# A change to a kernel

A Trainium2 kernel in Tile for eight cores. Each change is traced through the code before it is run; then its result is given, and at the end why.

## The inputs

From the reference program:

~~~python
D_MODEL = 2048
BATCH = 1
SEQ = 512
DEPTH = 1
CHUNK = 64
EPS = 1e-6
MIN_FORGET = 1e-30
A_VAL = 128
A_KEY = 128
A_VW = D_MODEL // 2
A_HEADS = A_VW // A_VAL
A_KW = A_HEADS * A_KEY
B_WIDTH = D_MODEL // 2
B_WINDOWS = (2, 4, 8, 16)
B_GROUPS = len(B_WINDOWS)
B_GW = B_WIDTH // B_GROUPS
IN_SIZES = (A_KW, A_KW, A_VW, A_VW, B_WIDTH, B_WIDTH, D_MODEL, D_MODEL)
IN_COLS = sum(IN_SIZES)
IN_SPLITS = [int(v) for v in np.cumsum(IN_SIZES)[:-1]]
kernel_name = "hybrid_hgrn2_pool_gated_trunk"
_drawn_inputs = setup_float32
def setup_float32(seed: int = 0) -> dict:
    key = jax.random.key(0)
    ks = jax.random.split(key, 16)
    nrm = jax.random.normal
    f32 = jnp.float32
    return {
        "x": nrm(ks[0], (BATCH, SEQ, D_MODEL), f32),
        "c": nrm(ks[1], (BATCH, D_MODEL), f32),
        "w_ada": nrm(ks[2], (DEPTH, D_MODEL, 3 * D_MODEL), f32) * (0.5 * D_MODEL ** -0.5),
        "b_ada": nrm(ks[3], (DEPTH, 3 * D_MODEL), f32) * 0.02,
        "norm_pre": 1.0 + 0.1 * nrm(ks[4], (DEPTH, D_MODEL), f32),
        "norm_post": 1.0 + 0.1 * nrm(ks[5], (DEPTH, D_MODEL), f32),
        "w_in": nrm(ks[6], (DEPTH, D_MODEL, IN_COLS), f32) * D_MODEL ** -0.5,
        "lower_bounds": nrm(ks[7], (DEPTH, A_KW), f32),
        "hgrn_norm": 1.0 + 0.1 * nrm(ks[8], (DEPTH, A_VW), f32),
        "pool_w": nrm(ks[9], (DEPTH, B_GROUPS, B_GW, B_GW), f32) * B_GW ** -0.5,
        "pool_scale": 1.0 + 0.1 * nrm(ks[10], (DEPTH, B_WIDTH), f32),
        "w_proj_a": nrm(ks[11], (DEPTH, A_VW, D_MODEL), f32) * A_VW ** -0.5,
        "w_proj_b": nrm(ks[12], (DEPTH, B_WIDTH, D_MODEL), f32) * B_WIDTH ** -0.5,
        "w_out": nrm(ks[13], (DEPTH, D_MODEL, D_MODEL), f32) * D_MODEL ** -0.5,
    }
def setup_float32(seed=0):
    import zlib
    import numpy as np
    out = dict(_drawn_inputs(seed))
    spreads = {}
    factors = {}
    for name, (base, spread) in spreads.items():
        noise = np.random.default_rng([zlib.crc32(name.encode()), seed]).standard_normal(out[name].shape)
        drawn = base * np.exp(spread * noise) if base else spread * noise
        out[name] = __import__('jax').numpy.asarray(drawn.astype(out[name].dtype))
    for name, factor in factors.items():
        out[name] = (out[name] * factor).astype(out[name].dtype)
    return out
def setup_inputs():
    return {k: jnp.asarray(v).astype(jnp.bfloat16) for k, v in setup_float32(0).items()}
~~~

## The kernel

This version passes the check below.

~~~python
import contextlib
import ml_dtypes
import numpy as np
import concourse.tile as tile
from concourse import bass, mybir
BF = mybir.dt.bfloat16
F32 = mybir.dt.float32
U16 = mybir.dt.uint16
A = mybir.AluOpType
AF = mybir.ActivationFunctionType
EPS = 1e-6
MIN_FORGET = 1e-30
GROUPS = [list(range(8))]
WINDOWS = (2, 4, 8, 16)
def input_shard_spec():
    return {}
def _constants():
    eye = np.eye(128, dtype=np.float32)
    s = np.arange(128)[:, None]
    t = np.arange(128)[None, :]
    def pairs(h):
        return ((s // (2 * h)) == (t // (2 * h))) & (s % (2 * h) < h) & (t % (2 * h) >= h)
    top = (s == t) | pairs(16) | pairs(32) | pairs(64)
    masks = [top, pairs(8), pairs(4), pairs(2), pairs(1)]
    cst = np.concatenate([eye] + [np.tile(m.astype(np.float32), (1, 4)) for m in masks], axis=1)
    bands = []
    for w in WINDOWS:
        d = t - s
        same = ((d >= 0) & (d < w)) / float(w) - eye
        first = ((d >= 0) & (d < w)) / np.minimum(t + 1, w).astype(np.float32) - eye
        prev = (d + 128 < w) / float(w)
        bands.append(np.concatenate([same, prev, first], axis=1))
    return cst.astype(ml_dtypes.bfloat16), np.stack(bands).astype(ml_dtypes.bfloat16)
def kernel(tc: tile.TileContext, ins: dict, outs: list) -> None:
    nc = tc.nc
    V, S, G, T = nc.vector, nc.scalar, nc.gpsimd, nc.tensor
    pid = nc.partition_id()
    out = outs[0][0]
    cst_np, band_np = _constants()
    cst_d = nc.inline_tensor(cst_np, name="cst")
    band_d = nc.inline_tensor(band_np, name="band")
    with (
        tc.sbuf_pool(name="sb", bufs=1) as sb,
        tc.sbuf_pool(name="wk", bufs=2) as wk,
        tc.psum_pool(name="acc", bufs=4) as acc,
        tc.psum_pool(name="aux", bufs=4) as aux,
        tc.manual_schedule(engines={mybir.EngineType.PE, mybir.EngineType.Activation, mybir.EngineType.DVE, mybir.EngineType.Pool}),
    ):
        def st(shape, dt, name, tag=None):
            return sb.tile(shape, dt, name=name, tag=tag or name)
        w_ada = ins["w_ada"][0].rearrange("(k p) n -> p k n", p=128)
        w_in = ins["w_in"][0].rearrange("(k p) n -> p k n", p=128)
        xv = ins["x"][0].rearrange("(a p) n -> p a n", p=128)
        b_ada = ins["b_ada"][0]
        ld = nc.sync.dma_start
        ld_small = nc.gpsimd.dma_start
        rows = st([42, 128], BF, "rows")
        V.memset(rows[:], 0.0)
        warm = st([128, 2], F32, "warm")
        V.memset(warm[:], 0.0)
        S.activation(warm[:, 1:2], warm[:, 0:1], AF.Sigmoid)
        cst = st([128, 128 + 5 * 512], BF, "cst")
        x_sb = st([128, 4, 2048], BF, "x_sb", "big_a")
        x_own = st([128, 4, 256], BF, "x_own")
        wsc = st([128, 16, 256], BF, "wsc")
        wsh = st([128, 16, 256], BF, "wsh")
        wg0 = st([128, 16, 256], BF, "wg0")
        wg1 = st([128, 16, 256], BF, "wg1")
        wfq = st([128, 2, 16, 128], BF, "wfq", "big_b")
        wv = st([128, 2, 16, 128], BF, "wv", "big_f")
        wz = st([128, 2, 16, 128], BF, "wz", "big_c")
        ssall = st([128, 8, 4], F32, "ssall")
        scall = st([128, 8, 2], F32, "scall")
        shall = st([128, 8, 2], F32, "shall")
        front = contextlib.ExitStack()
        cc = front.enter_context(tc.collective(replica_groups=GROUPS, shared_outs=[ssall[:], scall[:], shall[:]], sems=3))
        def after(ins, *a, **kw):
            d = ld(*a, **kw)
            tc.add_manual_dep(d.ins, ins.ins.name, mybir.DependencyInfo(mybir.DependencyClass.Sync, mybir.DependencyReason.DATA), reason="load order")
        def gate_cols_src(seg, ks):
            return w_in[:, ks, bass.ds(pid * 256 + seg, 256)]
        def ada_src(seg, ks):
            return w_ada[:, ks, bass.ds(pid * 256 + seg, 256)]
        K4 = [slice(4 * j, 4 * j + 4) for j in range(4)]
        ld(out=cst[:, 0:128], in_=cst_d[:, 0:128])
        ld(out=x_sb[:, 0, :], in_=xv[:, 0, :])
        ld(out=x_own[:], in_=xv[:, :, bass.ds(pid * 256, 256)])
        ld(out=x_sb[:, 1, :], in_=xv[:, 1, :])
        for j in range(2):
            ld(out=wsc[:, K4[j], :], in_=ada_src(2048, K4[j]))
        ld_small(out=rows[0:16, :], in_=ins["c"][0].rearrange("(k p) -> k p", p=128))
        ld_small(out=rows[16:32, :], in_=ins["norm_pre"][0].rearrange("(k p) -> k p", p=128))
        for j in (1, 0, 2):
            ld_small(out=rows[32 + 2 * j:34 + 2 * j, :], in_=b_ada[bass.ds(pid * 256 + 2048 * j, 256)].rearrange("(k p) -> k p", p=128))
        ld_small(out=rows[38:40, :], in_=ins["norm_post"][0][bass.ds(pid * 256, 256)].rearrange("(k p) -> k p", p=128))
        ld_small(out=rows[40:41, :], in_=ins["hgrn_norm"][0:1, bass.ds(pid * 128, 128)])
        ld_small(out=rows[41:42, :], in_=ins["pool_scale"][0:1, bass.ds(pid * 128, 128)])
        ident = cst[:, 0:128]
        def mask(m):
            return cst[:, 128 + 512 * m:128 + 512 * (m + 1)]
        wmt = st([128, 512], BF, "wmt")
        V.memset(wmt[:], 0.0)
        mhalf = st([128, 4], F32, "mhalf")
        V.memset(mhalf[:], -0.5)
        ones1 = st([128, 1], BF, "ones1")
        V.memset(ones1[:], 1.0)
        onesb = st([128, 128], BF, "onesb")
        V.memset(onesb[:], 1.0)
        onesf = st([128, 128], F32, "onesf")
        V.memset(onesf[:], 1.0)
        epst = st([128, 1], F32, "epst")
        V.memset(epst[:], EPS)
        Ssuf = st([128, 512], F32, "Ssuf")
        V.memset(Ssuf[:], 1.0)
        def warm_up(n):
            pw_ = acc.tile([128, 512], F32, name="p", tag="acc")
            for _ in range(n):
                T.matmul(pw_[:], wmt[:, 0:128], wmt[:], start=True, stop=True)
        warm_up(8)
        ssx = st([128, 4], F32, "ssx")
        sqj = st([128, 256], F32, "sqj")
        sqk = st([128, 256], F32, "sqk")
        for a in range(4):
            if a % 2 == 0:
                S.activation(sqj[:], x_own[:, a, :], AF.Square, accum_out=ssx[:, a:a + 1])
            else:
                V.tensor_tensor_reduce(out=sqk[:], in0=x_own[:, a, :], in1=x_own[:, a, :], scale=1.0, scalar=0.0,
                                       op0=A.mult, op1=A.add, accum_out=ssx[:, a:a + 1])
        prow = aux.tile([128, 1024], BF, name="prow", tag="aux")
        T.transpose(prow[:, 0:32], rows[0:32, :], ident[0:32, 0:32])
        cols = st([128, 42], F32, "cols")
        col_ins = V.tensor_copy(cols[:, 0:32], prow[:, 0:32])
        csig = st([128, 16], F32, "csig")
        S.activation(csig[:], cols[:, 0:16], AF.Sigmoid)
        cact = st([128, 16], BF, "cact")
        V.tensor_tensor(out=cact[:], in0=cols[:, 0:16], in1=csig[:], op=A.mult)
        warm_up(18)
        S.activation(warm[:, 1:2], warm[:, 0:1], AF.Sqrt)
        for j in range(2, 4):
            after(col_ins, out=wsc[:, K4[j], :], in_=ada_src(2048, K4[j]))
        for j in range(3):
            ld(out=wg0[:, K4[j], :], in_=gate_cols_src(6144, K4[j]))
        hT = st([128, 16 * 512], BF, "hT", "big_e")[:, 0:8192].rearrange("p (k f) -> p k f", k=16)
        def mod_cols(w, b, name):
            pm_ = aux.tile([128, 512], F32, name="pm_", tag="aux")
            for k in range(16):
                for j in range(2):
                    T.matmul(pm_[:, j:j + 1], w[:, k, j * 128:(j + 1) * 128], cact[:, k:k + 1],
                             start=(k == 0 and j == 0), stop=(k == 15), skip_group_check=True)
            m_ = st([128, 2], F32, name)
            return m_, V.tensor_tensor(out=m_[:], in0=pm_[:, 0:2], in1=cols[:, b:b + 2], op=A.add)
        sg = [None] * 4
        if True:
            def fsend(n_, dst, src):
                inc = cc.remote_dma_broadcast_einops(dst, src, remote_sem=cc.sems[n_], repeat="R p f -> S p R f")
                cc.wait_inc(cc.sems[n_], inc, acquire=[dst])
            fsend(0, ssall[:], ssx[:])
            rx = st([128, 12], F32, "rx")
            dgx = st([128, 4, 128], BF, "dgx")
            V.tensor_reduce(out=rx[:, 0:4], in_=ssall[:].rearrange("p r a -> p a r"), axis=mybir.AxisListType.X, op=A.add)
            S.activation(rx[:, 4:8], rx[:, 0:4], AF.Sqrt, bias=epst[:], scale=1.0 / 2048)
            V.reciprocal(rx[:, 8:12], rx[:, 4:8])
            for a in range(4):
                V.tensor_scalar(dgx[:, a, :], ident, rx[:, 8 + a:9 + a], None, op0=A.mult)
            def x_group(a, kg):
                pt = (aux if kg % 2 else acc).tile([128, 4, 128], F32, name="pt", tag="aux" if kg % 2 else "acc")
                for kk in range(4):
                    k = kg * 4 + kk
                    T.matmul(pt[:, kk, :], x_sb[:, a, k * 128:(k + 1) * 128], dgx[:, a, :], start=True, stop=True)
                return pt, hT[:, kg * 4:kg * 4 + 4, a * 128:(a + 1) * 128]
            for a in range(2):
                for kg in range(4):
                    pt, dst = x_group(a, kg)
                    if kg % 2 == 0:
                        V.tensor_copy(dst, pt[:])
                    else:
                        S.copy(dst, pt[:])
                if a == 0:
                    prow = aux.tile([128, 1024], BF, name="prow", tag="aux")
                    T.transpose(prow[:, 0:42], rows[:], ident[0:42, 0:42])
                    V.tensor_copy(cols[:, 32:42], prow[:, 32:42])
                    mscale, mod_ins = mod_cols(wsc, 34, "mscale")
                    fsend(1, scall[:], mscale[:])
            warm_up(4)
            after(mod_ins, out=wg0[:, K4[3], :], in_=gate_cols_src(6144, K4[3]))
            for i in range(2, 4):
                after(mod_ins, out=x_sb[:, i, :], in_=xv[:, i, :])
            for kh in (slice(0, 8), slice(8, 16)):
                after(mod_ins, out=wsh[:, kh, :], in_=ada_src(0, kh))
            for j in range(4):
                after(mod_ins, out=wfq[:, 0, K4[j], :], in_=w_in[:, K4[j], bass.ds(pid * 128 + 1024, 128)])
            smod = st([128, 8, 2], F32, "smod")
            V.scalar_tensor_tensor(out=smod[:], in0=scall[:], scalar=1.0,
                                   in1=cols[:, 16:32].rearrange("p (r j) -> p r j", j=2), op0=A.add, op1=A.mult)
            smk = smod[:].rearrange("p r j -> p (r j)")
            for k in range(16):
                hk = hT[:, k, 0:256]
                if k % 4 == 3:
                    S.activation(hk, hk, AF.Identity, scale=smk[:, k:k + 1])
                else:
                    V.tensor_scalar(hk, hk, smk[:, k:k + 1], None, op0=A.mult)
            pg = [acc.tile([128, 512], F32, name="p", tag="acc") for _ in range(2)]
            def gate_part(j, t0, t1):
                for k in range(16):
                    T.matmul(pg[j][:, t0:t1], wg0[:, k, j * 128:(j + 1) * 128], hT[:, k, t0:t1], start=(k == 0), stop=(k == 15))
            def x_late(a):
                for kg in range(4):
                    pt, dst = x_group(a, kg)
                    if kg < 3:
                        V.tensor_tensor(out=dst, in0=pt[:], in1=smk[:, kg * 4:kg * 4 + 4].unsqueeze(2).broadcast_to([128, 4, 128]), op=A.mult)
                    else:
                        for kk in range(4):
                            S.activation(dst[:, kk, :], pt[:, kk, :], AF.Identity, scale=smk[:, kg * 4 + kk:kg * 4 + kk + 1])
            gate_part(0, 0, 256)
            x_late(2)
            gate_part(1, 0, 256)
            x_late(3)
            gate_part(0, 256, 384)
            gate_part(1, 256, 384)
            mshift, shift_ins = mod_cols(wsh, 32, "mshift")
            fsend(2, shall[:], mshift[:])
            gate_part(0, 384, 512)
            S.activation(warm[:, 1:2], warm[:, 0:1], AF.Sigmoid)
            gate_part(1, 384, 512)
            shb = st([128, 16], BF, "shb")
            V.tensor_copy(shb[:], shall[:].rearrange("p r j -> p (r j)"))
            pgb = aux.tile([128, 512], F32, name="pgb", tag="aux")
            for j in range(2):
                for k in range(16):
                    T.matmul(pgb[:, j:j + 1], wg0[:, k, j * 128:(j + 1) * 128], shb[:, k:k + 1],
                             start=(k == 0 and j == 0), stop=(k == 15), skip_group_check=True)
            gbias = st([128, 2], F32, "gbias")
            for k in range(16):
                V.tensor_scalar(hT[:, k, :], hT[:, k, :], shall[:, k // 2, k % 2:k % 2 + 1], None, op0=A.add)
            V.tensor_copy(gbias[:], pgb[:, 0:2])
            for j in range(2):
                sg[j] = st([128, 512], BF, f"sgate{j}")
                S.activation(sg[j][:], pg[j][:], AF.Sigmoid, bias=gbias[:, j:j + 1])
        front.close()
        def late(*a, **kw):
            after(shift_ins, *a, **kw)
        for kh in (slice(0, 8), slice(8, 16)):
            late(out=wfq[:, 1, kh, :], in_=w_in[:, kh, bass.ds(pid * 128, 128)])
        late(out=wv[:, 1, :, :], in_=w_in[:, :, bass.ds(pid * 128 + 4096, 128)])
        late(out=wv[:, 0, :, :], in_=w_in[:, :, bass.ds(pid * 128 + 2048, 128)])
        grp = pid // 2
        band = st([128, 384], BF, "band")
        late(out=band[:], in_=band_d[bass.ds(grp, 1), :, :].rearrange("a p n -> p (a n)"))
        late(out=wz[:, 0, :, :], in_=w_in[:, :, bass.ds(pid * 128 + 5120, 128)])
        late(out=cst[:, 128:], in_=cst_d[:, 128:])
        pw = st([128, 2, 128], BF, "pw")
        pool_w = ins["pool_w"][0].rearrange("g c d -> (g c) d")
        for a in range(2):
            late(out=pw[:, a, :], in_=pool_w[bass.ds(grp * 256 + a * 128, 128), bass.ds((pid % 2) * 128, 128)])
        late(out=wz[:, 1, :, :], in_=w_in[:, :, bass.ds(pid * 128 + 3072, 128)])
        late(out=wg1[:], in_=w_in[:, :, bass.ds(pid * 256 + 8192, 256)])
        wpa = st([128, 8, 256], BF, "wpa")
        wpb = st([128, 8, 256], BF, "wpb")
        wo = st([128, 16, 256], BF, "wo", "big_f")
        wgate = st([128, 16, 256], BF, "wgate", "big_b")
        ya = st([128, 512], BF, "ya")
        yb = st([128, 512], BF, "yb")
        y_all = st([128, 2, 8, 512], BF, "y_all", "big_a")
        ya_all = y_all[:, 0]
        yb_all = y_all[:, 1]
        pool_all = st([128, 8, 512], BF, "pool_all")
        def proj_cols(w, off=0):
            p = acc.tile([128, 512], F32, name="p", tag="acc")
            for k in range(16):
                T.matmul(p[:], w[:, k, off:off + 128], hT[:, k, :], start=(k == 0), stop=(k == 15))
            return p
        with tc.collective(replica_groups=GROUPS, shared_outs=[pool_all[:], y_all[:]], sems=3) as ycc:
            def send(n_, dst, src):
                inc = ycc.remote_dma_broadcast_einops(dst, src, remote_sem=ycc.sems[n_], repeat="R p f -> S p R f")
                ycc.wait_inc(ycc.sems[n_], inc, acquire=[dst])
            pf = proj_cols(wfq[:, 0])
            sf = st([128, 512], F32, "sf")
            kk_ = st([128, 512], F32, "kk_")
            S.activation(sf[:], pf[:], AF.Sigmoid)
            S.activation(kk_[:], pf[:], AF.Sigmoid, scale=-1.0)
            F = st([128, 512], F32, "F")
            P = st([128, 512], F32, "P")
            V.tensor_scalar(F[:], sf[:], MIN_FORGET, None, op0=A.max)
            V.tensor_scalar(P[:], sf[:], MIN_FORGET, None, op0=A.max)
            tots = [F]
            for lv in range(7):
                tv = tots[-1][:].rearrange("p (b two) -> p b two", two=2)
                ntot = st([128, 256 >> lv], F32, f"tot{lv}")
                V.tensor_tensor(out=ntot[:], in0=tv[:, :, 0], in1=tv[:, :, 1], op=A.mult)
                tots.append(ntot)
            pq = proj_cols(wfq[:, 1])
            sq = wk.tile([128, 512], F32, name="sq", tag="sg")
            S.activation(sq[:], pq[:], AF.Sigmoid)
            q = st([128, 512], F32, "q")
            V.tensor_tensor(out=q[:], in0=pq[:], in1=sq[:], op=A.mult)
            vt = st([128, 2, 4, 128], BF, "vt")
            for w_ in (1, 0):
                p = acc.tile([128, 512], F32, name="p", tag="acc")
                for i in range(4):
                    for k in range(16):
                        T.matmul(p[:, i * 128:(i + 1) * 128], hT[:, k, i * 128:(i + 1) * 128], wv[:, w_, k, :], start=(k == 0), stop=(k == 15))
                S.copy(vt[:, w_], p[:].rearrange("p (i f) -> p i f", i=4))
            QK = []
            for lv in range(7):
                h = 1 << lv
                nb = 512 // (2 * h)
                def v4(t):
                    return t[:].rearrange("p (b two h) -> p b two h", two=2, h=h)
                qk = st([128, 512], BF, f"qk{lv}")
                QK.append(qk)
                tv = tots[lv][:].rearrange("p (b two) -> p b two", two=2)
                G.tensor_tensor(out=v4(qk)[:, :, 0, :], in0=v4(kk_)[:, :, 0, :], in1=v4(Ssuf)[:, :, 0, :], op=A.mult)
                V.tensor_tensor(out=v4(qk)[:, :, 1, :], in0=v4(q)[:, :, 1, :], in1=v4(P)[:, :, 1, :], op=A.mult)
                G.tensor_tensor(out=v4(Ssuf)[:, :, 0, :], in0=v4(Ssuf)[:, :, 0, :],
                                in1=tv[:, :, 1:2].broadcast_to([128, nb, h]), op=A.mult)
                V.tensor_tensor(out=v4(P)[:, :, 1, :], in0=v4(P)[:, :, 1, :],
                                in1=tv[:, :, 0:1].broadcast_to([128, nb, h]), op=A.mult)
            tot = tots[7]
            qP = st([128, 512], BF, "qP")
            kS = st([128, 512], BF, "kS")
            qb = st([128, 512], BF, "qb")
            kb = st([128, 512], BF, "kb")
            V.tensor_copy(qb[:], q[:])
            S.copy(kb[:], kk_[:])
            V.tensor_tensor(out=qP[:], in0=q[:], in1=P[:], op=A.mult)
            G.tensor_tensor(out=kS[:], in0=kk_[:], in1=Ssuf[:], op=A.mult)
            def silu_cols(off, name):
                p = proj_cols(wz[:, off])
                s_ = wk.tile([128, 512], F32, name="s_", tag="sg")
                S.activation(s_[:], p[:], AF.Sigmoid)
                z = st([128, 512], F32, name)
                V.tensor_tensor(out=z[:], in0=p[:], in1=s_[:], op=A.mult)
                return z
            def gate_cols(j, p=None, k0=0):
                p = p or acc.tile([128, 512], F32, name="p", tag="acc")
                for k in range(k0, 16):
                    T.matmul(p[:], wg1[:, k, (j - 2) * 128:(j - 1) * 128], hT[:, k, :], start=(k == 0), stop=(k == 15))
                sg[j] = st([128, 512], BF, f"sgate{j}")
                S.activation(sg[j][:], p[:], AF.Sigmoid)
            pooled = st([128, 512], BF, "pooled")
            pp = aux.tile([128, 512], F32, name="pp", tag="aux")
            for i in range(4):
                o_ = pp[:, i * 128:(i + 1) * 128]
                T.matmul(o_, vt[:, 1, i, :], band[:, 256:384] if i == 0 else band[:, 0:128], start=True, stop=(i == 0))
                if i:
                    T.matmul(o_, vt[:, 1, i - 1, :], band[:, 128:256], start=False, stop=True)
            pooled_ins = V.tensor_copy(pooled[:], pp[:])
            send(0, pool_all[:], pooled[:])
            after(pooled_ins, out=wpb[:], in_=ins["w_proj_b"][0].rearrange("(k p) n -> p k n", p=128)[:, :, bass.ds(pid * 256, 256)])
            after(pooled_ins, out=wpa[:], in_=ins["w_proj_a"][0].rearrange("(k p) n -> p k n", p=128)[:, :, bass.ds(pid * 256, 256)])
            after(pooled_ins, out=wo[:], in_=ins["w_out"][0].rearrange("(k p) n -> p k n", p=128)[:, :, bass.ds(pid * 256, 256)])
            after(pooled_ins, out=wgate[:], in_=w_ada[:, :, bass.ds(pid * 256 + 4096, 256)])
            zb = silu_cols(0, "zb")
            pk = aux.tile([128, 1024], BF, name="pk", tag="aux")
            for c in range(3):
                T.transpose(pk[:, c * 128:(c + 1) * 128], kS[:, c * 128:(c + 1) * 128], ident)
            kST = st([128, 384], BF, "kST")
            S.copy(kST[:], pk[:, 0:384])
            sc = st([128, 512], BF, "sc")
            ps = aux.tile([128, 512], F32, name="ps", tag="aux")
            for c in range(4):
                b = c * 128
                T.matmul(ps[:, b:b + 128], kb[:, b:b + 128], qb[:, b:b + 128], start=True, stop=True)
                for lv in (4, 5, 6):
                    h = 1 << lv
                    for o in range(0, 128, 2 * h):
                        T.matmul(ps[o:o + h, b + o + h:b + o + 2 * h], QK[lv][:, b + o:b + o + h],
                                 QK[lv][:, b + o + h:b + o + 2 * h], start=True, stop=True, tile_position=(0, o))
            V.tensor_tensor(out=sc[:], in0=ps[:], in1=mask(0), op=A.mult)
            pu = acc.tile([128, 512], F32, name="p", tag="acc")
            for c in range(3):
                T.matmul(pu[:, c * 128:(c + 1) * 128], kST[:, c * 128:(c + 1) * 128], vt[:, 0, c, :], start=True, stop=True)
            for m, lv in ((1, 3), (2, 2), (3, 1), (4, 0)):
                ps = aux.tile([128, 512], F32, name="ps", tag="aux")
                for c in range(4):
                    b = c * 128
                    T.matmul(ps[:, b:b + 128], QK[lv][:, b:b + 128], QK[lv][:, b:b + 128], start=True, stop=True)
                V.copy_predicated(sc[:], mask(m).bitcast(U16), ps[:])
            state = st([128, 3, 128], F32, "state")
            stb = st([128, 3, 128], BF, "stb")
            V.tensor_copy(state[:, 0, :], pu[:, 0:128])
            for c in (1, 2):
                V.scalar_tensor_tensor(out=state[:, c, :], in0=state[:, c - 1, :], scalar=tot[:, c:c + 1],
                                       in1=pu[:, c * 128:(c + 1) * 128], op0=A.mult, op1=A.add)
            V.tensor_copy(stb[:], state[:])
            mine2 = st([128, 2, 512], BF, "mine2")
            V.tensor_copy(mine2[:], pool_all[:, bass.ds(grp * 2, 2), :])
            za = silu_cols(1, "za")
            po = aux.tile([128, 512], F32, name="po", tag="aux")
            for c in range(4):
                b = c * 128
                T.matmul(po[:, b:b + 128], vt[:, 0, c, :], sc[:, b:b + 128], start=True, stop=(c == 0))
                if c:
                    T.matmul(po[:, b:b + 128], stb[:, c - 1, :], qP[:, b:b + 128], start=False, stop=True)
            pm = aux.tile([128, 512], F32, name="pm", tag="aux")
            for a in range(2):
                T.matmul(pm[:], pw[:, a, :], mine2[:, a, :], start=(a == 0), stop=(a == 1))
            yb_ins = V.scalar_tensor_tensor(out=yb[:], in0=pm[:], scalar=cols[:, 41:42], in1=zb[:], op0=A.mult, op1=A.mult)
            send(1, yb_all, yb[:])
            pg2 = acc.tile([128, 512], F32, name="p", tag="acc")
            for k in range(5):
                T.matmul(pg2[:], wg1[:, k, 0:128], hT[:, k, :], start=(k == 0), stop=False)
            osq = st([128, 512], BF, "osq")
            S.activation(osq[:], po[:], AF.Square)
            zo = st([128, 512], F32, "zo")
            V.scalar_tensor_tensor(out=zo[:], in0=po[:], scalar=cols[:, 40:41], in1=za[:], op0=A.mult, op1=A.mult)
            pn = aux.tile([128, 512], F32, name="pn", tag="aux")
            for c in range(4):
                T.matmul(pn[:, c:c + 1], osq[:, c * 128:(c + 1) * 128], ones1[:], start=True, stop=True)
            ro = st([128, 8], F32, "ro")
            V.tensor_scalar(ro[:, 0:4], pn[:, 0:4], 1.0 / 128, EPS, op0=A.mult, op1=A.add)
            G.tensor_tensor(out=ro[:, 4:8], in0=ro[:, 0:4], in1=mhalf[:], op=A.pow)
            dg = st([128, 4, 128], BF, "dg")
            for c in range(4):
                V.tensor_scalar(dg[:, c, :], ident, ro[:, 4 + c:5 + c], None, op0=A.mult)
            gate_cols(2, pg2, 5)
            pr = aux.tile([128, 512], F32, name="pr", tag="aux")
            T.matmul(pr[:], onesb[:], dg[:].rearrange("p c t -> p (c t)"), start=True, stop=True)
            ya_ins = V.tensor_tensor(out=ya[:], in0=pr[:], in1=zo[:], op=A.mult)
            send(2, ya_all, ya[:])
            gate_cols(3)
            S.activation(warm[:, 1:2], warm[:, 0:1], AF.Sqrt)
        mgx0 = st([128, 8, 2, 256], BF, "mgx0", "big_d0")
        mgx1 = st([128, 8, 2, 256], BF, "mgx1", "big_d1")
        mg_all = [mgx0[:], mgx1[:]]
        mg = [st([128, 2, 256], BF, "mg0"), st([128, 2, 256], BF, "mg1")]
        y_own = st([128, 4, 256], BF, "y_own")
        y_x = st([128, 4, 8, 256], BF, "y_x", "big_e")
        ssg = st([128, 4, 8, 1], F32, "ssg")
        sso = st([128, 4], F32, "sso")
        with tc.collective(replica_groups=GROUPS, shared_outs=[mgx0[:], mgx1[:], y_x[:], ssg[:]], sems=10) as cc:
            def send2(n_, dst, src, pat):
                inc = cc.remote_dma_broadcast_einops(dst, src, remote_sem=cc.sems[n_], repeat=pat)
                cc.wait_inc(cc.sems[n_], inc, acquire=[dst])
            for part, (t0, t1) in enumerate(((0, 256), (256, 512))):
                m1 = []
                for j in range(2):
                    pb = acc.tile([128, 512], F32, name="p", tag="acc")
                    for k in range(8):
                        T.matmul(pb[:, 0:256], wpb[:, k, j * 128:(j + 1) * 128], yb_all[:, k, t0:t1], start=(k == 0), stop=(k == 7))
                    m1.append(wk.tile([128, 256], BF, name="m1"))
                    V.tensor_tensor(out=m1[j][:], in0=pb[:, 0:256], in1=sg[2 + j][:, t0:t1], op=A.mult)
                for j in range(2):
                    pa = acc.tile([128, 512], F32, name="p", tag="acc")
                    for k in range(8):
                        T.matmul(pa[:, 0:256], wpa[:, k, j * 128:(j + 1) * 128], ya_all[:, k, t0:t1], start=(k == 0), stop=(k == 7))
                    m2 = wk.tile([128, 256], BF, name="m2")
                    V.tensor_tensor(out=m2[:], in0=pa[:, 0:256], in1=sg[j][:, t0:t1], op=A.mult)
                    V.tensor_tensor(out=mg[part][:, j, :], in0=m1[j][:], in1=m2[:], op=A.add)
                send2(part, mg_all[part], mg[part][:], "R p j f -> S p R j f")
            pgc = aux.tile([128, 512], F32, name="pgc", tag="aux")
            for j in range(2):
                for k in range(16):
                    T.matmul(pgc[:, j:j + 1], wgate[:, k, j * 128:(j + 1) * 128], cact[:, k:k + 1],
                             start=(k == 0 and j == 0), stop=(k == 15), skip_group_check=True)
            gpc = st([128, 2], F32, "gpc")
            V.tensor_tensor(out=gpc[:], in0=pgc[:, 0:2], in1=cols[:, 36:38], op=A.add)
            V.tensor_tensor(out=gpc[:], in0=gpc[:], in1=cols[:, 38:40], op=A.mult)
            gdg = st([128, 2, 128], F32, "gdg")
            for j in range(2):
                V.tensor_scalar(gdg[:, j, :], ident, gpc[:, j:j + 1], None, op0=A.mult)
            pgr = aux.tile([128, 512], F32, name="pgr", tag="aux")
            gp = st([128, 256], F32, "gp")
            fin = st([128, 16], F32, "fin")
            ogs = []
            def finish(i):
                V.tensor_reduce(out=fin[:, i:i + 1], in_=ssg[:, i], axis=mybir.AxisListType.XY, op=A.add)
                S.activation(fin[:, 4 + i:5 + i], fin[:, i:i + 1], AF.Sqrt, bias=epst[:], scale=1.0 / 2048)
                V.reciprocal(fin[:, 8 + i:9 + i], fin[:, 4 + i:5 + i])
                V.scalar_tensor_tensor(out=y_own[:, i, :], in0=ogs[i][:], scalar=fin[:, 8 + i:9 + i], in1=x_own[:, i, :],
                                       op0=A.mult, op1=A.add)
                send2(6 + i, y_x[:, i], y_own[:, i, :], "R p f -> S p R f")
                nc.sync.dma_start(out=out[i * 128:(i + 1) * 128, :], in_=y_x[:, i].rearrange("p r f -> p (r f)"))
            for i in range(4):
                src, lo = mg_all[i // 2], (i % 2) * 128
                p = acc.tile([128, 512], F32, name="p", tag="acc")
                for k in range(16):
                    T.matmul(p[:, 0:256], src[:, k // 2, k % 2, lo:lo + 128], wo[:, k, :], start=(k == 0), stop=(k == 15))
                if i == 0:
                    T.matmul(pgr[:, 0:256], onesf[:], gdg[:].rearrange("p j f -> p (j f)"), start=True, stop=True)
                    S.copy(gp[:], pgr[:, 0:256])
                junk = wk.tile([128, 256], BF, name="junk")
                S.activation(junk[:], p[:, 0:256], AF.Square, accum_out=sso[:, i:i + 1])
                send2(2 + i, ssg[:, i], sso[:, i:i + 1], "R p f -> S p R f")
                ogs.append(wk.tile([128, 256], F32, name="og"))
                V.tensor_tensor(out=ogs[i][:], in0=p[:, 0:256], in1=gp[:], op=A.mult)
                if i:
                    finish(i - 1)
            finish(3)
~~~

## The check

Each version is built for the chip and then run in the instruction-level simulator with its race detector on. The run must end, and the outputs must be finite and agree with the reference within bounds. A version can fail by a data race, a semaphore race, a deadlock, NaN or inf, wrong values, a read of memory that it has not written, or a refusal by the build. The simulator fills memory that was never written with NaN and refuses most reads of bytes that still belong to an earlier tile. Tile gives a tile its slot at its first write; tiles of one tag take their slots in the order in which the code first writes them, while other ready work may be reordered; a deadlock over slots is found when the kernel is built. The race detector takes semaphore waits and drains, with what follows from them, as order. Queue order serves between TensorE's matmuls and transposes, except in the row-tile case below; on another engine it does not order a compute instruction's write after an earlier compute instruction's read, whatever the distance. It also counts as data races, when nothing orders them, two engines on one PSUM bank and 32-partition quadrant, reads included; two matmuls from different row tiles of one tiling mode into one bank and quadrant; and two Pool instructions in which different Q7 cores both read or both write the same 16 partitions, the cores being counted from each operand's start partition. A wait on an engine's compute instruction covers its earlier compute instructions. Most reads of SBUF or PSUM bytes last written under another tensor's name are refused, padding included.

## Change 1, to the kernel above

~~~diff
--- before.py
+++ after.py
@@ -3,6 +3,8 @@
 import numpy as np
 import concourse.tile as tile
 from concourse import bass, mybir
+from concourse.libnrt import PhysicalAddress, logical_to_physical_core_id
+from concourse.replica_groups import get_dma_mask_from_physical
 BF = mybir.dt.bfloat16
 F32 = mybir.dt.float32
 U16 = mybir.dt.uint16
@@ -134,19 +136,19 @@
         S.activation(csig[:], cols[:, 0:16], AF.Sigmoid)
         cact = st([128, 16], BF, "cact")
         V.tensor_tensor(out=cact[:], in0=cols[:, 0:16], in1=csig[:], op=A.mult)
-        warm_up(18)
+        warm_up(16)
         S.activation(warm[:, 1:2], warm[:, 0:1], AF.Sqrt)
         for j in range(2, 4):
             after(col_ins, out=wsc[:, K4[j], :], in_=ada_src(2048, K4[j]))
         for j in range(3):
             ld(out=wg0[:, K4[j], :], in_=gate_cols_src(6144, K4[j]))
         hT = st([128, 16 * 512], BF, "hT", "big_e")[:, 0:8192].rearrange("p (k f) -> p k f", k=16)
-        def mod_cols(w, b, name):
-            pm_ = aux.tile([128, 512], F32, name="pm_", tag="aux")
-            for k in range(16):
+        def mod_mms(pm_, w, ks):
+            for k in ks:
                 for j in range(2):
                     T.matmul(pm_[:, j:j + 1], w[:, k, j * 128:(j + 1) * 128], cact[:, k:k + 1],
                              start=(k == 0 and j == 0), stop=(k == 15), skip_group_check=True)
+        def mod_add(pm_, b, name):
             m_ = st([128, 2], F32, name)
             return m_, V.tensor_tensor(out=m_[:], in0=pm_[:, 0:2], in1=cols[:, b:b + 2], op=A.add)
         sg = [None] * 4
@@ -168,6 +170,8 @@
                     k = kg * 4 + kk
                     T.matmul(pt[:, kk, :], x_sb[:, a, k * 128:(k + 1) * 128], dgx[:, a, :], start=True, stop=True)
                 return pt, hT[:, kg * 4:kg * 4 + 4, a * 128:(a + 1) * 128]
+            pmod = aux.tile([128, 512], F32, name="pm_", tag="aux")
+            mod_mms(pmod, wsc, range(8))
             for a in range(2):
                 for kg in range(4):
                     pt, dst = x_group(a, kg)
@@ -179,7 +183,8 @@
                     prow = aux.tile([128, 1024], BF, name="prow", tag="aux")
                     T.transpose(prow[:, 0:42], rows[:], ident[0:42, 0:42])
                     V.tensor_copy(cols[:, 32:42], prow[:, 32:42])
-                    mscale, mod_ins = mod_cols(wsc, 34, "mscale")
+                    mod_mms(pmod, wsc, range(8, 16))
+                    mscale, mod_ins = mod_add(pmod, 34, "mscale")
                     fsend(1, scall[:], mscale[:])
             warm_up(4)
             after(mod_ins, out=wg0[:, K4[3], :], in_=gate_cols_src(6144, K4[3]))
@@ -200,8 +205,8 @@
                 else:
                     V.tensor_scalar(hk, hk, smk[:, k:k + 1], None, op0=A.mult)
             pg = [acc.tile([128, 512], F32, name="p", tag="acc") for _ in range(2)]
-            def gate_part(j, t0, t1):
-                for k in range(16):
+            def gate_part(j, t0, t1, ks=range(16)):
+                for k in ks:
                     T.matmul(pg[j][:, t0:t1], wg0[:, k, j * 128:(j + 1) * 128], hT[:, k, t0:t1], start=(k == 0), stop=(k == 15))
             def x_late(a):
                 for kg in range(4):
@@ -212,12 +217,15 @@
                         for kk in range(4):
                             S.activation(dst[:, kk, :], pt[:, kk, :], AF.Identity, scale=smk[:, kg * 4 + kk:kg * 4 + kk + 1])
             gate_part(0, 0, 256)
+            gate_part(1, 0, 256, range(8))
             x_late(2)
-            gate_part(1, 0, 256)
+            gate_part(1, 0, 256, range(8, 16))
             x_late(3)
             gate_part(0, 256, 384)
             gate_part(1, 256, 384)
-            mshift, shift_ins = mod_cols(wsh, 32, "mshift")
+            pmod = aux.tile([128, 512], F32, name="pm_", tag="aux")
+            mod_mms(pmod, wsh, range(16))
+            mshift, shift_ins = mod_add(pmod, 32, "mshift")
             fsend(2, shall[:], mshift[:])
             gate_part(0, 384, 512)
             S.activation(warm[:, 1:2], warm[:, 0:1], AF.Sigmoid)
@@ -424,11 +432,12 @@
         mgx1 = st([128, 8, 2, 256], BF, "mgx1", "big_d1")
         mg_all = [mgx0[:], mgx1[:]]
         mg = [st([128, 2, 256], BF, "mg0"), st([128, 2, 256], BF, "mg1")]
-        y_own = st([128, 4, 256], BF, "y_own")
-        y_x = st([128, 4, 8, 256], BF, "y_x", "big_e")
+        y_x = [st([128, 8, 256], BF, f"y_x{i}", f"big_y{i}") for i in range(4)]
+        for i in range(4):
+            G.memset(y_x[i][:], 0.0)
         ssg = st([128, 4, 8, 1], F32, "ssg")
         sso = st([128, 4], F32, "sso")
-        with tc.collective(replica_groups=GROUPS, shared_outs=[mgx0[:], mgx1[:], y_x[:], ssg[:]], sems=10) as cc:
+        with tc.collective(replica_groups=GROUPS, shared_outs=[mgx0[:], mgx1[:], ssg[:]] + [t[:] for t in y_x], sems=10) as cc:
             def send2(n_, dst, src, pat):
                 inc = cc.remote_dma_broadcast_einops(dst, src, remote_sem=cc.sems[n_], repeat=pat)
                 cc.wait_inc(cc.sems[n_], inc, acquire=[dst])
@@ -463,14 +472,27 @@
             gp = st([128, 256], F32, "gp")
             fin = st([128, 16], F32, "fin")
             ogs = []
+            def to_rank0(i):
+                for arm in tc.SwitchCoreId([mybir.EngineType.Pool], n=128):
+                    r = arm.logical % 8
+                    if r == 0:
+                        n_ = 0
+                        for q_ in range(1, 8):
+                            peer = PhysicalAddress.from_phys(logical_to_physical_core_id(arm.logical + q_, arm.node_id_4), node_id=arm.node_id_4)
+                            n_ += bin(get_dma_mask_from_physical(peer.phys, arm.pa.phys)).count("1")
+                        cc.wait_inc(cc.sems[6 + i], n_, acquire=[y_x[i][:]])
+                    else:
+                        root = PhysicalAddress.from_phys(logical_to_physical_core_id(arm.logical - r, arm.node_id_4), node_id=arm.node_id_4)
+                        cc.remote_dma(y_x[i][:, r, :], y_x[i][:, r, :], remote_sem=cc.sems[6 + i], pid=root.pnc, routing_id=root.rid,
+                                      dma_engine_mask=get_dma_mask_from_physical(arm.pa.phys, root.phys))
             def finish(i):
                 V.tensor_reduce(out=fin[:, i:i + 1], in_=ssg[:, i], axis=mybir.AxisListType.XY, op=A.add)
                 S.activation(fin[:, 4 + i:5 + i], fin[:, i:i + 1], AF.Sqrt, bias=epst[:], scale=1.0 / 2048)
                 V.reciprocal(fin[:, 8 + i:9 + i], fin[:, 4 + i:5 + i])
-                V.scalar_tensor_tensor(out=y_own[:, i, :], in0=ogs[i][:], scalar=fin[:, 8 + i:9 + i], in1=x_own[:, i, :],
+                V.scalar_tensor_tensor(out=y_x[i][:, bass.ds(pid, 1), :], in0=ogs[i][:].unsqueeze(1), scalar=fin[:, 8 + i:9 + i], in1=x_own[:, i, :].unsqueeze(1),
                                        op0=A.mult, op1=A.add)
-                send2(6 + i, y_x[:, i], y_own[:, i, :], "R p f -> S p R f")
-                nc.sync.dma_start(out=out[i * 128:(i + 1) * 128, :], in_=y_x[:, i].rearrange("p r f -> p (r f)"))
+                to_rank0(i)
+                nc.sync.dma_start(out=out[i * 128:(i + 1) * 128, :], in_=y_x[i][:].rearrange("p r f -> p (r f)"))
             for i in range(4):
                 src, lo = mg_all[i // 2], (i % 2) * 128
                 p = acc.tile([128, 512], F32, name="p", tag="acc")
~~~

### Trace

1. Hunks in order.
- Imports: `PhysicalAddress`, `logical_to_physical_core_id`, `get_dma_mask_from_physical`.
- `warm_up(18)` becomes `warm_up(16)`: one acc tile, fewer matmuls.
- `mod_cols` splits into `mod_mms` and `mod_add`.
- `pmod` (aux) is opened before the x groups; k 0..7 run there and k 8..15 after the second `prow`.
- `gate_part` gets `ks`. The 0:256 part of `pg[1]` runs k 0..7 before `x_late(2)` and k 8..15 after it.
- The shift uses a second `pmod` in one run.
- `y_own` [128,4,256] goes. `y_x` was one tile in tag `big_e`; it becomes four tiles [128,8,256] with tags `big_y0`..`big_y3`, zeroed by `G.memset`, all in `shared_outs`.
- `to_rank0` replaces the broadcast on sems 6..9. `finish` writes `y_x[i][:, bass.ds(pid, 1), :]`.

2. Do the aux slots still turn? There are four banks. First writes in code order: `prow`, `pmod`, `pt`(0,1), `pt`(0,3), then the second `prow`. The fifth takes the first `prow`'s bank, whose last reader is `V.tensor_copy(cols[:, 0:32], ...)`, well earlier. The next is `pt`(1,1), which may need `pmod`'s bank. `mod_mms(pmod, wsc, range(8, 16))` and `mod_add` both stand before it in code, so no TensorE instruction ahead of the release depends on `pt`(1,1). No cycle.

3. Does the split sum in `pmod` survive? k=0, j=0 has `start=True`: the bank's bits clear and column 0 is written. k=0, j=1 finds a clear bit and overwrites. k=7 adds to both columns. The x groups in between, with their own starts, write other banks, since live tiles never share one. k=8 adds and k=15 closes. `cols[:, 34:36]` is written by the second `prow` copy before `mod_add`. k 0..7 need `wsc` K4[0] and K4[1], loaded at the start. The split matches the old sum.

4. Does the split in `pg[1]` survive? k=0 starts columns 0:256; k 1..7 add. `x_late(2)` writes `pt` banks and `hT[:, :, 256:384]`, not columns 0:256. k 8..15 then add in the same bank, with no start in it between. The next start there, `gate_part(1, 256, 384)`, comes after the close and clears bits, not data. Acc holds `pg[0]`, `pg[1]` and two turning `pt`; each `pt` is evacuated by V or S without needing a later matmul. This closes.

5. Are the new elementwise operands legal? `ogs[i][:].unsqueeze(1)` is [128,1,256], as are the output slice and `x_own[:, i, :].unsqueeze(1)`. All three are SBUF with every start at partition 0, and the dynamic offset is in the free dimension. The shapes agree.

6. Are all bytes of `y_x[i]` written before the output DMA? On rank 3, column block 3 comes from V and the rest from `G.memset(y_x[i][:], 0.0)`, so nothing unwritten is read. The Pool `wait_inc` with `acquire=[y_x[i][:]]` covers rank 0 before its output DMA. Ranks 1..7 output zeros in the other seven blocks. Whether their outputs are compared is not in the printed lines.

7. Semaphore count: rank 0 waits for the sum of bits of `get_dma_mask_from_physical(peer.phys, arm.pa.phys)` for q 1..7, while each sender passes `get_dma_mask_from_physical(arm.pa.phys, root.phys)`. The argument order agrees: source, then root. Each sem 6+i serves one i only, so waits do not mix. That one increment per mask bit is right depends on the builder, and the lines are not shown. The memset stands before entry to the collective that lists these tiles, which is what would order it before remote writes.

8. Space. Previously `y_x` lay in `big_e` with `hT`, 16384 B each, costing nothing extra. Now four new tags cost 4 × 8·256·2 = 16384 B, while `y_own` returns 2048 B. Growth is 14336 B, large enough to add everything. Per partition, bufs=1 in `sb`, padded to 32 B:
- `rows` 256, `warm` 32, `cst` 5376, `big_a` 16384, `x_own` 2048: 24096.
- `wsc`, `wsh`, `wg0`, `wg1`, `big_b`, `big_f`, `big_c`, 7 × 8192 = 57344: 81440.
- `ssall`, `scall`, `shall` 256; `wmt` 1024; `mhalf`, `ones1`, `epst` 96; `onesb` 256; `onesf` 512; `Ssuf` 2048: 85632.
- `ssx` 32, `sqj` and `sqk` 2048, `cols` 192, `csig` 64, `cact` 32: 88000.
- `big_e` 16384: 104384.
- `mscale`, `mshift` 64; `rx` 64; `dgx` 1024; `smod` 64; `shb`, `gbias` 64: 105664.
- four `sgate` 4096, `band` 768, `pw` 512: 111040.
- `wpa`, `wpb` 8192; `ya`, `yb` 2048; `pool_all` 8192: 129472.
- `sf`, `kk_`, `F`, `P` 8192; `tot0`..`tot6` 2048; `q` 2048; `vt` 2048: 143808.
- seven `qk` 7168; `qP`, `kS`, `qb`, `kb` 4096; `zb`, `za` 4096: 159168.
- `pooled` 1024, `kST` 768, `sc` 1024, `state` 1536, `stb` 768, `mine2` 2048: 166336.
- `osq` 1024, `zo` 2048, `ro` 32, `dg` 1024: 170464.
- `mgx0`, `mgx1` 16384; `mg0`, `mg1` 2048: 188896.
- `y_x0`..`y_x3` 16384: 205280.
- `ssg` 128, `sso` 32, `gpc` 32, `gdg` 1024, `gp` 1024, `fin` 64: 207584.
- `wk`, two slots each: `sg` 4096, `m1` 1024, `m2` 1024, `junk` 1024, `og` 2048 = 9216: 216800.

9. Against the limit: the Trainium skill's SBUF page gives 224 KiB active on trn2, less 16 KiB of DMA-descriptor scratch, about 208 KiB usable, or 212992 B. The total exceeds it by 3808 B. The version before is 216800 − 14336 = 202464 B, which fits. Could a tag be counted twice? `big_a`, `big_b`, `big_f` and `big_e` are each counted once, and `big_d0`, `big_d1`, `big_c` have one tile each. Could the four new tiles reuse a dead tile's bytes? Here, without `offset=`, only a common tag shares slots in a pool, and `f"big_y{i}"` occurs nowhere else.

10. Weighing. The TensorE reorderings in steps 2 to 4 hold. The rank-0 gather in steps 6 and 7 leaves open its increment count and which outputs are compared. The space excess would be met first, while the kernel is built, on any schedule. The forecast is a build refusal for lack of SBUF. The doubt is the exact usable limit, since the excess is under 4 KiB.

Verdict before the run: the build refuses it (chance of passing: 27 in 100).

### Result

The version was refused by the build.

~~~text
ValueError: Not enough space for pool "wk" with 9 kb per partition, max_allocated=0 in MemoryType.SB. There was 5.125 kb per partition left
Pool allocated at kernel.py:60
~~~

## Trying a fix

Steps 8 and 9 found this fault. Their 9216 B for `wk` are the message's 9 kb; 5.125 kb left is 5248 B, so 3968 B are missing, against their 3808. The tags `big_y0` to `big_y3` took 16384 B; tags of dead 8192 B weight tiles can hold them.

~~~diff
--- before.py
+++ after.py
@@ -433,5 +433,5 @@
         mg_all = [mgx0[:], mgx1[:]]
         mg = [st([128, 2, 256], BF, "mg0"), st([128, 2, 256], BF, "mg1")]
-        y_x = [st([128, 8, 256], BF, f"y_x{i}", f"big_y{i}") for i in range(4)]
+        y_x = [st([128, 8, 256], BF, f"y_x{i}", ("wsc", "wsh", "wg0", "big_c")[i]) for i in range(4)]
         for i in range(4):
             G.memset(y_x[i][:], 0.0)
~~~

Four 4096 B tiles move into 8192 B slots, so 16384 B return and 12416 B remain spare. `wsc`, `wsh`, `wg0` and `wz` have their last matmuls in code before `G.memset`, which writes each new tile whole, so slots turn without a cycle. The refusal could have hidden a fault in the rank-0 gather: the mask-bit count on sems 6 to 9, or outputs compared on other ranks. That is the main doubt. Chance of passing: 72 in 100.

The patched version passed the check.

The run confirms that the shared tags give `wk` its room, and that the gather on sems 6 to 9 passes the simulator's check; the patched version was not run on a chip. The patch cures the fault for the check and keeps the whole change. It gives up the separate slots: each `G.memset` now waits for the last use of its weight tile, for `big_c` the matmuls of `silu_cols(1, "za")`. The 12416 B of spare are arithmetic, which the run does not print.

## Why change 1 failed

Without `offset=`, only tiles of one tag share slots in a pool, sized to the largest, and the open SBUF pools together must fit in about 208 KiB usable per partition. The code gives the sizes and the Trainium skill's SBUF page the limit. Before the change `y_x` shared tag `big_e` with `hT`, both 16384 B, so the output tile cost no space of its own.

On a chip. The build refuses this version, so no program exists and nothing reaches a chip.

The trace in hindsight. Steps 8 and 9 decided it, by the right cause. The tile list recounts to 207584 B for `sb` and 9216 B for `wk`.

Step 9 is off: "exceeds it by 3808 B". The message gives 9216 − 5248 = 3968 B, so against 212992 B another 160 B are taken that the printed tiles do not show.

Step 6 holds for rank 0, though its wording "The Pool `wait_inc`" should not be read as a wait that Pool executes: by default the call only announces the count, and later accesses of `y_x[i]` on this core, the output DMA among them, wait for it.

The result settles step 10's doubt about the limit. Steps 6 and 7 left open the output comparison, the count per mask bit and the order of the memset before remote writes, the last a guess. The patched version changes only the tags of `y_x` and passed, so the check accepts the gather as the change wrote it.

To carry over. When a tile leaves a shared tag for tags of its own, add its full bytes to the pool and total every pool per partition with `bufs`, since the pool refused may be one allocated later than the pool that grew, as `wk` was here.
